# Transformer block: differential and grouped-query attention with expert-choice mixture of experts

A Trainium2 kernel in Tile, and a series of changes to it. Each change is traced through the code, then its result is given.

The kernel normalises 528 tokens, projects them for two attention branches, merges the gated branches, routes tokens to 16 experts and writes the normalised sum. Most matmul operands are split, mainly by `hi_lo`, into a high and a low part, and three matmuls per product accumulate in PSUM. `project` walks the weight list `order`, prefetching through three `wraw` slots and two `wh` and `wl` slots. Under `tc.manual_schedule()` the attention work is interleaved in Python: `mix` alternates a head's scores with projections, and `Task` objects defer softmax scaling, transposes and norms by a modelled clock. Tile supplies the semaphores and grants each slot at a tile's first write.

## The inputs

The reference program's inputs, by name, type and shape:

~~~text
x: float32 [1, 512, 1024]
meta_tokens: float32 [16, 1024]
g_mix: float32 [1, 1024]
w_in: float32 [1, 1024, 6656]
lambda_q1: float32 [1, 64]
lambda_k1: float32 [1, 64]
lambda_q2: float32 [1, 64]
lambda_k2: float32 [1, 64]
g_subln: float32 [1, 128]
g_qnorm: float32 [1, 128]
g_knorm: float32 [1, 128]
w_branch_a: float32 [1, 1024, 1024]
w_branch_b: float32 [1, 1024, 1024]
w_out: float32 [1, 1024, 1024]
g_ffn: float32 [1, 1024]
w_router: float32 [1, 1024, 16]
w_gate: float32 [1, 16, 1024, 512]
w_up: float32 [1, 16, 1024, 512]
w_down: float32 [1, 16, 512, 1024]
g_final: float32 [1024]
~~~

## The kernel

This version passes the check below.

~~~python
import math
from contextlib import ExitStack
import numpy as np
import concourse.bass as bass
import concourse.tile as tile
from concourse import mybir
from concourse._compat import with_exitstack
F32 = mybir.dt.float32
F32R = mybir.dt.float32r
U32 = mybir.dt.uint32
I32 = mybir.dt.int32
AF = mybir.ActivationFunctionType
OP = mybir.AluOpType
AX = mybir.AxisListType
PSUM = bass.MemoryType.PSUM
DRAM = bass.MemoryType.DRAM
P = 128
D = 1024
S = 512
M = 16
L = S + M
HL = L // 2
NC = D // P
NH = 8
EPS = 1e-6
GRID_W = 64
THETA = 10000.0
NE = 16
FF = 512
CAP = 2 * L // NE
LAM_INIT = 0.8 - 0.6 * math.exp(-0.0)
QT = [(128 * i, 128) for i in range(4)] + [(S, M)]
C_QA, C_KA, C_VA, C_QB, C_KB, C_VB, C_GA, C_GB = 0, 1024, 2048, 3072, 4096, 4352, 4608, 5632
def MANUAL(tc):
    return tc.manual_schedule()
def shape_constants():
    pos = np.concatenate([np.arange(M, L), np.arange(M)])
    dist = np.abs(pos[:S, None] - pos[None, :]).astype(np.float32)
    dist[:, S:] = 0.0
    bias = -4.0 * dist
    n = np.arange(S)
    row = np.concatenate([n // GRID_W, np.zeros(M)]).astype(np.float32)
    col = np.concatenate([n % GRID_W, np.zeros(M)]).astype(np.float32)
    half = 64
    inv = np.float32(THETA) ** (-np.arange(0, half, 2, dtype=np.float32) / np.float32(half))
    inv = inv.astype(np.float32)
    ar = (row[None, :] * inv[:, None]).astype(np.float32)
    ac = (col[None, :] * inv[:, None]).astype(np.float32)
    cr, sr, cc, sc = np.cos(ar), np.sin(ar), np.cos(ac), np.sin(ac)
    cosT = np.concatenate([cr, cr, cc, cc]).astype(np.float32)
    sinT = np.concatenate([-sr, sr, -sc, sc]).astype(np.float32)
    ident = np.eye(P, dtype=np.float32)
    return {"c_bias": bias, "c_cos": cosT, "c_sin": sinT, "c_ident": ident}
@with_exitstack
def block_kernel(ctx: ExitStack, tc: tile.TileContext, x, meta_tokens, g_mix, w_in,
                 lambda_q1, lambda_k1, lambda_q2, lambda_k2, g_subln, g_qnorm, g_knorm,
                 w_branch_a, w_branch_b, w_out, g_ffn, w_router, w_gate, w_up, w_down,
                 g_final, c_bias, c_cos, c_sin, c_ident, out):
    nc = tc.nc
    w_in = w_in[0]
    wa, wb, wo = w_branch_a[0], w_branch_b[0], w_out[0]
    w_router, w_gate, w_up, w_down = w_router[0], w_gate[0], w_up[0], w_down[0]
    xr = x[0]
    ctx.enter_context(MANUAL(tc))
    def bcast(ap, n):
        return bass.AP(tensor=ap.tensor, offset=ap.offset, ap=[[0, P], [1, n]])
    def column(ap, n):
        return bass.AP(tensor=ap.tensor, offset=ap.offset, ap=[[1, n], [1, 1]])
    const = ctx.enter_context(tc.tile_pool(name="const", bufs=1))
    dram = ctx.enter_context(tc.tile_pool(name="dram", bufs=1, space=DRAM))
    keep = ctx.enter_context(tc.tile_pool(name="keep", bufs=1))
    wk = ctx.enter_context(tc.tile_pool(name="wk", bufs=1))
    psum = ctx.enter_context(tc.tile_pool(name="psum", bufs=1, space=PSUM))
    acc = dram.tile([L, D], F32, name="acc")
    urow = dram.tile([L, D], F32, name="urow")
    xT = dram.tile([NC, P, L], F32, name="xT")
    ident = const.tile([P, P], F32, name="ident")
    ones = const.tile([P, 2], F32R, name="ones")
    onef = const.tile([P, 2], F32, name="onef")
    gcol = const.tile([P, 3], F32, name="gcol")
    gsub, gq, gk = gcol[:, 0:1], gcol[:, 1:2], gcol[:, 2:3]
    zero = const.tile([P, 1], F32, name="zero")
    nlam = const.tile([P, 1], F32, name="nlam")
    idxu = const.tile([CAP, NE], U32, name="idxu")
    affc = const.tile([CAP, NE], F32, name="affc")
    rows = [const.tile([2, L - 256], F32, name=f"rows{i}") for i in range(2)]
    cols5 = [const.tile([P, 4, 5], F32, name=f"cols5{i}") for i in range(2)]
    sel = const.tile([P, 2, 2], F32R, name="sel")
    self32 = const.tile([P, 2, 2], F32, name="self32")
    def pz(w=HL):
        return psum.tile([P, 512], F32, tag="z", bufs=2, name="pz")
    def psc():
        return psum.tile([P, 2, 512], F32, tag="s", bufs=2, name="psc")
    def ptr():
        return psum.tile([P, 512], F32, tag="t", bufs=2, name="ptr")
    clk = [0.0]
    tasks = []
    class Task:
        def __init__(self, gen, delay=0.0, holds=()):
            self.gen, self.ready, self.holds = gen, clk[0] + delay, set(holds)
            tasks.append(self)
        def step(self):
            try:
                delay, freed = next(self.gen)
                self.ready = clk[0] + delay
                self.holds -= set(freed)
                return True
            except StopIteration:
                tasks.remove(self)
                return False
    def tick():
        for t in list(tasks):
            if t in tasks and t.ready <= clk[0]:
                t.step()
    def flush(name):
        while True:
            held = [t for t in tasks if name in t.holds]
            if not held:
                return
            held[0].step()
    def ftile(tag, name, bufs=1, dt=F32, m=P, own=None):
        while True:
            held = [t for t in tasks if tag in t.holds and own not in t.holds]
            if len(held) < bufs:
                break
            held[0].step()
        return wk.tile([m, L], dt, tag=tag, bufs=bufs, name=name)
    def mm(out, lhsT, rhs, start, stop, **kw):
        nc.tensor.matmul(out, lhsT=lhsT, rhs=rhs, start=start, stop=stop, **kw)
        n = 1
        for d in rhs.shape[1:]:
            n *= d
        clk[0] += max(107.0, n / 2.4 + 2.5)
    def tr(out, in_):
        m = in_.shape[0]
        nc.tensor.transpose(out, in_, ident[:m, :m])
        clk[0] += m / 1.2
    def halves(ap):
        return ap.rearrange("p (a b) -> p a b", a=2)
    def chunks(ap, c=4):
        return ap.rearrange("p (c q) -> p c q", c=c)
    def half(hf):
        return slice(hf * HL, (hf + 1) * HL)
    def hi_lo(hi, lo, src):
        nc.scalar.copy(hi, src)
        nc.vector.tensor_sub(lo, src, hi.bitcast(F32))
    def rsqrt(y, a, t, b=None):
        b = a if b is None else b
        nc.vector.tensor_scalar(y.bitcast(I32), a.bitcast(I32), -0.5, 1597463007.0, op0=OP.mult, op1=OP.add)
        nc.vector.tensor_scalar(b, a, -0.5, None, op0=OP.mult)
        for _ in range(3):
            nc.vector.tensor_mul(t, y, y)
            nc.vector.tensor_mul(t, t, b)
            nc.vector.scalar_tensor_tensor(y, t, 1.5, y, op0=OP.add, op1=OP.mult)
    def rstd_col(ss, m, n):
        c = wk.tile([P, 3], F32, tag="rs", bufs=2, name="rs")
        a, y, t = c[:m, 0:1], c[:m, 1:2], c[:m, 2:3]
        nc.vector.tensor_scalar(a, ss, 1.0 / n, EPS, op0=OP.mult, op1=OP.add)
        rsqrt(y, a, t)
        return y
    def drain(gen):
        for _ in gen:
            pass
    nc.sync.dma_start(ident, c_ident)
    u_h = keep.tile([P, NC, L], F32R, tag="u_h", name="u_h")
    u_l = keep.tile([P, NC, L], F32R, tag="u_l", name="u_l")
    stream = []
    loaded, split = {}, {}
    def load_weights(j):
        if j < len(stream) and j not in loaded:
            w, c0 = stream[j]
            raw = wk.tile([P, NC, P], F32, tag="wraw", bufs=3, name="wraw")
            nc.sync.dma_start(raw, w[:, c0:c0 + P].rearrange("(c p) f -> p c f", p=P))
            loaded[j] = raw
    def split_weights(j):
        if j < len(stream) and j not in split:
            load_weights(j)
            wh = wk.tile([P, NC, P], F32R, tag="wh", bufs=2, name="wh")
            wl = wk.tile([P, NC, P], F32R, tag="wl", bufs=2, name="wl")
            hi_lo(wh, wl, loaded[j])
            split[j] = wh, wl
            load_weights(j + 3)
    def project(j, sh, sl, evac, step=4):
        split_weights(j)
        wh, wl = split.pop(j)
        split[j] = None
        for hf in range(2):
            cs = half(hf)
            ps = pz()
            seq = [(a[:, c, :], b[:, c, cs]) for c in range(NC) for a, b in ((wh, sh), (wh, sl), (wl, sh))]
            for i, (a, b) in enumerate(seq):
                mm(ps[:, :HL], a, b, i == 0, i == len(seq) - 1)
                if i % step == step - 1 and i + 1 < len(seq):
                    yield
                if hf == 0 and i == len(seq) // 2:
                    split_weights(j + 1)
            evac(hf, cs, ps[:, :HL])
            yield
    order = []
    for h in range(NH):
        order += [("qa", w_in, C_QA + h * P), ("ka", w_in, C_KA + h * P), ("va", w_in, C_VA + h * P)]
    order += [("kb", w_in, C_KB), ("qb", w_in, C_QB), ("vb", w_in, C_VB)]
    for h in range(NH):
        if h + 1 < NH:
            order.append(("qb", w_in, C_QB + (h + 1) * P))
        if h in (0, 1):
            order.append((("kb", w_in, C_KB + P), ("vb", w_in, C_VB + P))[h])
        order += [("ga", w_in, C_GA + h * P), ("ya", wa, h * P)]
    for d in range(NC):
        if d == 0:
            order += [("gb", w_in, C_GB), ("gb", w_in, C_GB + P)]
        elif d > 1:
            order.append(("gb", w_in, C_GB + d * P))
        order.append(("yb", wb, d * P))
    for d in range(NC):
        order.append(("wo", wo, d * P))
    stream += [(w, c) for _, w, c in order]
    jof = {}
    seen = {}
    for j, (n, _, _) in enumerate(order):
        jof[n, seen.get(n, 0)] = j
        seen[n] = seen.get(n, 0) + 1
    sub = ExitStack()
    first = sub.enter_context(tc.tile_pool(name="first", bufs=2))
    gm = first.tile([P, D], F32, name="gm", bufs=1)
    nc.gpsimd.dma_start(gm, bcast(g_mix, D))
    hts = []
    for i, (q0, m) in enumerate(QT):
        ht = first.tile([P, D], F32, tag="ht", bufs=5, name="ht")
        nc.sync.dma_start(ht[:m], xr[q0:q0 + m, :] if q0 < S else meta_tokens)
        hts.append(ht)
    for j in range(3):
        load_weights(j)
    for i, (q0, m) in enumerate(QT):
        ht = hts[i]
        junk = first.tile([P, D], F32, tag="junk", name="junk")
        ss = first.tile([P, 1], F32, tag="ss", name="ss")
        nc.scalar.activation(junk[:m], ht[:m], AF.Square, accum_out=ss[:m])
        y = rstd_col(ss[:m], m, D)
        hn = first.tile([P, D], F32, tag="hn", name="hn")
        nc.vector.scalar_tensor_tensor(hn[:m], ht[:m], y, gm[:m], op0=OP.mult, op1=OP.mult)
        xt = first.tile([P, NC, P], F32, tag="xt", name="xt")
        for b in range(2):
            pt = ptr()
            for c in range(4):
                nc.tensor.transpose(pt[:, c * m:(c + 1) * m],
                                    ht[:m, (4 * b + c) * P:(4 * b + c + 1) * P], ident[:m, :m])
            nc.scalar.copy(xt[:, 4 * b:4 * b + 4, :m], chunks(pt[:, :4 * m]))
        nc.gpsimd.dma_start(xT[:, :, q0:q0 + m].rearrange("c p q -> p c q"), xt[:, :, :m])
        for b in range(2):
            pt = ptr()
            for c in range(4):
                nc.tensor.transpose(pt[:, c * m:(c + 1) * m],
                                    hn[:m, (4 * b + c) * P:(4 * b + c + 1) * P], ident[:m, :m])
            hi_lo(u_h[:, 4 * b:4 * b + 4, q0:q0 + m], u_l[:, 4 * b:4 * b + 4, q0:q0 + m], chunks(pt[:, :4 * m]))
    nc.vector.memset(onef, 1.0 / P)
    nc.vector.tensor_copy(ones, onef)
    nc.vector.memset(zero, 0.0)
    nc.vector.memset(self32, 0.0)
    for b in range(2):
        nc.vector.memset(self32[:, b, b:b + 1], 1.0 / P)
    nc.vector.tensor_copy(sel, self32)
    for c in cols5:
        nc.vector.memset(c, 1.0)
    nc.gpsimd.dma_start(gsub, column(g_subln, P))
    nc.gpsimd.dma_start(gq, column(g_qnorm, P))
    nc.gpsimd.dma_start(gk, column(g_knorm, P))
    nc.vector.tensor_scalar(gsub, gsub, 1.0 - LAM_INIT, None, op0=OP.mult)
    lamv = first.tile([P, 4, 64], F32, name="lamv")
    for i, lv in enumerate((lambda_q1, lambda_k1, lambda_q2, lambda_k2)):
        nc.gpsimd.dma_start(lamv[:, i, :], bcast(lv, 64))
    lamp = first.tile([P, 2, 64], F32, name="lamp")
    lams = const.tile([P, 2], F32, name="lams")
    for i in range(2):
        nc.vector.tensor_mul(lamp[:, i, :], lamv[:, 2 * i, :], lamv[:, 2 * i + 1, :])
    nc.vector.reduce_sum(lams, lamp, axis=AX.X)
    nc.scalar.activation(lams, lams, AF.Exp)
    nc.vector.tensor_sub(nlam, lams[:, 1:2], lams[:, 0:1])
    nc.vector.tensor_scalar(nlam, nlam, -LAM_INIT, None, op0=OP.add)
    sub.close()
    biases = keep.tile([P, 2, 4, L], F32, tag="m1", name="biases")
    kbuf = keep.tile([P, 2, 2, L], F32R, tag="obf", name="kbuf")
    nc.gpsimd.dma_start(biases[:, 0], c_bias.rearrange("(i p) k -> p i k", p=P))
    oah = keep.tile([P, NH, L], F32R, tag="o_h", name="oah")
    oal = keep.tile([P, NH, L], F32R, tag="o_l", name="oal")
    st_b = ExitStack()
    at = st_b.enter_context(tc.tile_pool(name="at", bufs=1))
    pb = st_b.enter_context(tc.tile_pool(name="pb", bufs=1))
    cosT = pb.tile([P, L], F32, name="cosT")
    sinT = pb.tile([P, L], F32, name="sinT")
    nc.gpsimd.dma_start(cosT, c_cos)
    nc.gpsimd.dma_start(sinT, c_sin)
    def split_pair(tag, bufs=2):
        h = at.tile([P, L], F32R, tag=tag + "h", bufs=bufs, name=tag + "h")
        l = at.tile([P, L], F32R, tag=tag + "l", bufs=bufs, name=tag + "l")
        return h, l
    def proj_split(j, h, l):
        yield from project(j, u_h, u_l, lambda hf, cs, ps: hi_lo(h[:, cs], l[:, cs], ps))
    def values(j, v, name):
        box = {}
        def evac(hf, cs, ps):
            if hf == 0:
                box["z"] = ftile("f0", "zv", 2)
            nc.scalar.copy(box["z"][:, cs], ps)
        yield from project(j, u_h, u_l, evac)
        z = box["z"]
        vh, vl = v
        def turn():
            pt = ptr()
            for c in range(4):
                tr(pt[:, c * P:(c + 1) * P], z[:, c * P:(c + 1) * P])
            hi_lo(vh[:, :4, :], vl[:, :4, :], chunks(pt))
            yield 0, ()
            pt = ptr()
            tr(pt[:M, :P], z[:, S:])
            hi_lo(vh[:M, 4, :], vl[:M, 4, :], pt[:M, :P])
        Task(turn(), 700, ["f0", name])
    def v_tiles():
        return (at.tile([P, 5, P], F32R, tag="vh", bufs=2, name="vh"),
                at.tile([P, 5, P], F32R, tag="vl", bufs=2, name="vl"))
    def wt_tiles():
        return (at.tile([P, 4, L], F32R, tag="wth", name="wth"), at.tile([P, 4, L], F32R, tag="wtl", name="wtl"),
                at.tile([M, L], F32R, tag="wmh", name="wmh"), at.tile([M, L], F32R, tag="wml", name="wml"))
    def put_wt(wt, w, q0, m):
        th, tl, mh, ml = wt
        pt = ptr()
        for c in range(4):
            tr(pt[:, c * m:(c + 1) * m], w[:m, c * P:(c + 1) * P])
        pm = ptr()
        tr(pm[:M, :m], w[:m, S:])
        hi_lo(th[:, :, q0:q0 + m], tl[:, :, q0:q0 + m], chunks(pt[:, :4 * m]))
        hi_lo(mh[:, q0:q0 + m], ml[:, q0:q0 + m], pm[:M, :m])
    def apply_v(v, wt, hf):
        vh, vl = v
        th, tl, mh, ml = wt
        cs = half(hf)
        ps = pz()
        seq = [(a, b) for c in range(4) for a, b in (
            (vh[:, c, :], th[:, c, cs]), (vh[:, c, :], tl[:, c, cs]), (vl[:, c, :], th[:, c, cs]))]
        seq += [(vh[:M, 4, :], mh[:, cs]), (vh[:M, 4, :], ml[:, cs]), (vl[:M, 4, :], mh[:, cs])]
        for i, (a, b) in enumerate(seq):
            mm(ps[:, :HL], a, b, i == 0, i == len(seq) - 1)
        return ps[:, :HL]
    nrow = [0]
    def add_norm(sq, done, spread=None, holds=()):
        sh = ftile("sqh", "sqh", 1, F32R)
        sl = ftile("sql", "sql", 1, F32R)
        hi_lo(sh, sl, sq)
        Task(norm(sh, sl, done, spread), 2200, {"sqh", "sql", *holds})
    def norm(sh, sl, done, spread):
        i = nrow[0] % 2
        nrow[0] += 1
        row, c = rows[i], cols5[i]
        ps = pz()
        seq = [(b, x[:, cs], n) for b, cs, n in ((1, slice(256, L), L - 256), (0, slice(0, 256), 256))
               for x in (sh, sl)]
        for k, (b, x, n) in enumerate(seq):
            mm(ps[:2, :n], sel[:, b, :], x, k == 0, k == 3, skip_group_check=True)
        nc.scalar.copy(row, ps[:2, :L - 256])
        yield 1900, ("sqh", "sql")
        pt = ptr()
        for t, (o, n) in enumerate(((0, 128), (128, 128), (256, 16))):
            tr(pt[:n, 2 * t:2 * t + 2], row[:, o:o + n])
        a, y, t_ = c[:, 0, :], c[:, 1, :], c[:, 2, :]
        nc.vector.tensor_scalar(a[:, :4].rearrange("p (b t) -> p b t", b=2),
                                pt[:, :4].rearrange("p (t b) -> p b t", b=2), EPS, None, op0=OP.add)
        nc.vector.tensor_scalar(a[:M, 4:5], pt[:M, 5:6], EPS, None, op0=OP.add)
        rsqrt(y, a, t_, c[:, 3, :])
        if spread is None:
            done(c)
            return
        yield 3800, ()
        for hf in range(2):
            ps = pz()
            for k in range(4 * hf, 4 + hf):
                q0, m = QT[k]
                tr(ps[:, q0 % S:q0 % S + m], y[:m, k:k + 1].to_broadcast([m, P]))
            spread(hf, (slice(0, S), slice(S, L))[hf], ps[:, :(S, M)[hf]])
        done()
    def weigh(h, i, wt, combine, prev, after, tags=()):
        yield 0, ()
        w = combine()
        yield 1900, ()
        flush(prev)
        put_wt(wt, w, *QT[i])
        if after is not None:
            Task(after(), 1800, ["av", f"av{h}", *tags])
    def head_a(h, q, k, v, bias):
        qh, ql = q
        kh, kl = k
        wt = wt_tiles()
        flush(f"v{h}")
        def finish():
            o = ftile("f2", "oa", own=f"av{h}")
            sq = ftile("f3", "sqa", own=f"av{h}")
            for hf in range(2):
                ps = apply_v(v, wt, hf)
                nc.scalar.copy(o[:, half(hf)], ps)
                nc.scalar.activation(sq[:, half(hf)], ps, AF.Square)
                if hf == 0:
                    yield 0, ()
            def spread(hf, cs, rb):
                nc.vector.scalar_tensor_tensor(o[:, cs], o[:, cs], gsub, rb, op0=OP.mult, op1=OP.mult)
            add_norm(sq, lambda: hi_lo(oah[:, h, :], oal[:, h, :], o), spread, ["f2", "oa"])
        for i, (q0, m) in enumerate(QT):
            pss = [psc(), psc()]
            for hf in range(2):
                cs = half(hf)
                for n, (a, b) in enumerate(((qh, kh), (qh, kl), (ql, kh))):
                    for mp in range(2):
                        rs = slice(64 * mp, 64 * mp + 64)
                        mm(pss[mp][:m, hf, :HL], a[rs, q0:q0 + m], b[rs, cs], n == 0, n == 2)
            ls = at.tile([P, 4], F32, tag="ls", bufs=3, name="ls")
            pp = []
            for mp in range(2):
                sn = at.tile([P, L], F32, tag="sn", bufs=4, name="sn")
                nm = at.tile([P, 1], F32, tag="nm", bufs=4, name="nm")
                if i < 4:
                    bi = halves(bias[:, i, :])
                else:
                    bi = bass.AP(tensor=zero.tensor, offset=zero.offset,
                                 ap=[list(zero.ap[0]), [0, 2], [0, HL]])[:m]
                nc.vector.tensor_tensor_reduce(halves(sn[:m]), pss[mp][:m, :, :HL], bi, -0.125, 1e30,
                                               op0=OP.add, op1=OP.min, accum_out=nm[:m])
                nc.scalar.activation(sn[:m], sn[:m], AF.Exp, bias=nm[:m], scale=-1.0, accum_out=ls[:m, mp:mp + 1])
                pp.append(sn)
            def combine(ls=ls, pp=pp, m=m):
                nc.vector.reciprocal(ls[:m, 2:4], ls[:m, 0:2])
                nc.vector.tensor_scalar(pp[1][:m], pp[1][:m], ls[:m, 3:4], nlam[:m], op0=OP.mult, op1=OP.mult)
                nc.vector.scalar_tensor_tensor(pp[0][:m], pp[0][:m], ls[:m, 2:3], pp[1][:m],
                                               op0=OP.mult, op1=OP.add)
                return pp[0]
            hold = f"w{h}_{i}"
            Task(weigh(h, i, wt, combine, "av", finish if i == 4 else None, ("f2", "f3")),
                 3600, ["sn", hold])
            yield
    def proj_a(h, got):
        q = split_pair("q")
        k = kbuf[:, h % 2, 0, :], kbuf[:, h % 2, 1, :]
        v = v_tiles()
        got[h] = q, k, v
        yield from proj_split(jof["qa", h], *q)
        yield from proj_split(jof["ka", h], *k)
        yield from values(jof["va", h], v, f"v{h}")
    def mix(main, fill, steps, total):
        start = clk[0]
        for i, _ in enumerate(main):
            while fill is not None and clk[0] < start + (i + 1) * total / steps:
                try:
                    next(fill)
                except StopIteration:
                    fill = None
                tick()
        while fill is not None:
            try:
                next(fill)
            except StopIteration:
                fill = None
            tick()
    got = {}
    for _ in proj_a(0, got):
        tick()
    sc = P ** -0.5
    def rope(j, g, out_hl, cols, name=None):
        box = {}
        def evac(hf, cs, ps):
            if hf == 0:
                box["z"] = ftile("f0", "zb", 2)
                box["sq"] = ftile("f1", "sqb")
            z, sq = box["z"], box["sq"]
            nc.scalar.activation(z[:, cs], ps, AF.Copy, scale=g)
            nc.scalar.activation(sq[:, cs], ps, AF.Square)
        yield from project(j, u_h, u_l, evac)
        z, sq = box["z"], box["sq"]
        hi, lo = out_hl
        def rot(zp):
            yield 2600, ()
            nc.gpsimd.tensor_mul(zp, zp, sinT)
            nc.vector.tensor_mul(z, z, cosT)
            yield 1700, ()
            nc.vector.tensor_add(z, z, zp)
            if cols is not None:
                hi_lo(hi, lo, z)
        if cols is None:
            def spread(hf, cs, rb):
                if hf == 0:
                    flush("r" + name)
                nc.vector.tensor_mul(z[:, cs], z[:, cs], rb)
                nc.scalar.copy(hi[:, cs], z[:, cs])
                nc.vector.tensor_sub(lo[:, cs], z[:, cs], hi[:, cs].bitcast(F32))
            add_norm(sq, lambda: None, spread, ["f0", name])
        else:
            def done(c):
                nc.vector.tensor_scalar(cols[:, 0, :], c[:, 1, :], sc, None, op0=OP.mult)
                nc.vector.tensor_scalar(cols[:, 1, :], c[:, 1, :], -sc, None, op0=OP.mult)
            add_norm(sq, done, None, [name])
        zp = ftile("f1", "zp")
        for a, b in ((0, 32), (32, 0), (64, 96), (96, 64)):
            nc.scalar.dma_start(zp[a:a + 32], z[b:b + 32])
        Task(rot(zp), 0, ["f0", "f1", "r" + name, name])
    kb = [(pb.tile([P, L], F32R, name=f"kbh{n}"), pb.tile([P, L], F32R, name=f"kbl{n}")) for n in range(2)]
    vb = [None, None]
    qb = {}
    def proj_k(n):
        yield from rope(jof["kb", n], gk, kb[n], None, f"k{n}")
    def proj_v(n):
        vb[n] = v_tiles()
        yield from values(jof["vb", n], vb[n], f"vb{n}")
    def proj_q(h):
        q = split_pair("q")
        cols = at.tile([P, 2, 5], F32, tag="cols", bufs=2, name="cols")
        qb[h] = q, cols
        yield from rope(jof["qb", h], gq, q, cols, f"q{h}")
    def chain(*gens):
        for g in gens:
            yield from g
    T_PROJ = 48 * 112.5
    T_A = 8 * 5 * 12 * 112.5 / 8 + 2500 + 3400 + 1200
    T_B = T_A - 5 * 6 * 112.5 - 600
    for h in range(NH):
        if h + 1 < NH:
            nc.gpsimd.tensor_scalar(biases[:, (h + 1) % 2], biases[:, h % 2], 0.5, None, op0=OP.mult)
            fill = proj_a(h + 1, got)
            total = 3 * T_PROJ + 545
        else:
            fill = chain(proj_k(0), proj_q(0), proj_v(0))
            total = 3 * T_PROJ + 1500
        mix(head_a(h, *got[h], biases[:, h % 2]), fill, 5, total + T_A)
    obf = keep.tile([P, NH, L], F32, tag="obf", name="obf")
    m1 = keep.tile([P, NC, L], F32, tag="m1", name="m1")
    def head_b(h):
        (qh, ql), cols = qb[h]
        flush(f"q{h}")
        if h % 4 == 0:
            flush(f"k{h // 4}")
        kh, kl = kb[h // 4]
        v = vb[h // 4]
        wt = wt_tiles()
        def finish():
            if h % 4 == 0:
                flush(f"vb{h // 4}")
            for hf in range(2):
                nc.scalar.copy(obf[:, h, half(hf)], apply_v(v, wt, hf))
                if hf == 0:
                    yield 0, ()
        for i, (q0, m) in enumerate(QT):
            ps = psc()
            for hf in range(2):
                cs = half(hf)
                for n, (a, b) in enumerate(((qh, kh), (qh, kl), (ql, kh))):
                    mm(ps[:m, hf, :HL], a[:, q0:q0 + m], b[:, cs], n == 0, n == 2)
            nm = at.tile([P, 2], F32, tag="nmb", bufs=2, name="nmb")
            ls = at.tile([P, 4], F32, tag="ls", bufs=3, name="ls")
            p = at.tile([P, L], F32, tag="sn", bufs=4, name="pb")
            nc.vector.tensor_reduce(nm[:m, 0:1], ps[:m, :, :HL], axis=AX.XY, op=OP.max)
            nc.vector.tensor_mul(nm[:m, 1:2], nm[:m, 0:1], cols[:m, 1, i:i + 1])
            nc.scalar.activation(halves(p[:m]), ps[:m, :, :HL], AF.Exp, bias=nm[:m, 1:2],
                                 scale=cols[:m, 0, i:i + 1], accum_out=ls[:m, 0:1])
            def combine(ls=ls, p=p, m=m):
                nc.vector.reciprocal(ls[:m, 1:2], ls[:m, 0:1])
                nc.vector.tensor_scalar(p[:m], p[:m], ls[:m, 1:2], None, op0=OP.mult)
                return p
            Task(weigh(h, i, wt, combine, "av", finish if i == 4 else None), 2600, ["sn"])
            yield
    def gate(j, tag="f2", bufs=1):
        box = {}
        def evac(hf, cs, ps):
            if hf == 0:
                box["g"] = ftile(tag, "gate", bufs)
            nc.scalar.activation(box["g"][:, cs], ps, AF.Tanh, scale=0.5)
        yield from project(j, u_h, u_l, evac)
        return box["g"]
    def branch_a(d):
        g = yield from gate(jof["ga", d])
        def evac(hf, cs, ps):
            nc.vector.scalar_tensor_tensor(m1[:, d, cs], g[:, cs], 1.0, ps, op0=OP.add, op1=OP.mult)
        if d == 0:
            flush("av7")
            flush("oa")
        yield from project(jof["ya", d], oah, oal, evac)
    gates_b = {}
    def gate_b(d):
        gates_b[d] = yield from gate(jof["gb", d], *(("f0", 2) if d == 1 else ("f2", 1)))
    for h in range(NH):
        if h + 1 < NH:
            fill = chain(proj_q(h + 1), *([(proj_k, proj_v)[h](1)] if h < 2 else []), branch_a(h))
        else:
            fill = chain(branch_a(h), gate_b(0))
        mix(head_b(h), fill, 5, (3 + (h < 2)) * T_PROJ + T_B)
    def through(gen):
        for _ in gen:
            tick()
    through(gate_b(1))
    flush("sn")
    flush("av")
    assert not tasks
    st_b.close()
    pc = ctx.enter_context(tc.tile_pool(name="pc", bufs=1))
    mg_h = pc.tile([P, NC, L], F32R, tag="mg_h", name="mg_h")
    mg_l = pc.tile([P, NC, L], F32R, tag="mg_l", name="mg_l")
    obh = keep.tile([P, NH, L], F32R, tag="o_h", name="obh")
    obl = keep.tile([P, NH, L], F32R, tag="o_l", name="obl")
    for h in range(NH):
        hi_lo(obh[:, h, :], obl[:, h, :], obf[:, h, :])
    for d in range(NC):
        if d not in gates_b:
            drain(gate_b(d))
        g = gates_b[d]
        box = {}
        def evac(hf, cs, ps):
            if hf == 0:
                box["t"] = ftile("f3", "ybt")
            t = box["t"]
            nc.vector.scalar_tensor_tensor(t[:, cs], g[:, cs], 1.0, ps, op0=OP.add, op1=OP.mult)
            nc.vector.tensor_add(t[:, cs], t[:, cs], m1[:, d, cs])
            nc.scalar.activation(mg_h[:, d, cs], t[:, cs], AF.Copy, scale=0.5)
            nc.vector.scalar_tensor_tensor(mg_l[:, d, cs], t[:, cs], 0.5, mg_h[:, d, cs].bitcast(F32),
                                           op0=OP.mult, op1=OP.subtract)
        drain(project(jof["yb", d], obh, obl, evac))
    wrf = pc.tile([P, NC, NE], F32, name="wrf")
    nc.gpsimd.dma_start(wrf, w_router.rearrange("(c p) e -> p c e", p=P))
    gfc = pc.tile([P, NC], F32, name="gfc")
    nc.gpsimd.dma_start(gfc, bass.AP(tensor=g_ffn.tensor, offset=g_ffn.offset, ap=[[1, P], [P, NC]]))
    wr = pc.tile([P, NC, 2 * NE], F32R, name="wr")
    for c in range(NC):
        nc.vector.tensor_scalar(wrf[:, c, :], wrf[:, c, :], gfc[:, c:c + 1], None, op0=OP.mult)
    hi_lo(wr[:, :, :NE], wr[:, :, NE:], wrf)
    h2T = keep.tile([P, NC, L], F32, tag="m1", name="h2T")
    plg = psc()
    pss = psc()
    routed = []
    def route(d):
        box = {}
        def tiles():
            xt = ftile("f0", "xt2", 2)
            nc.gpsimd.dma_start(xt, xT[d])
            hh = ftile("sqh", "hh", 1, F32R)
            hl = ftile("sql", "hl", 1, F32R)
            qq = ftile("f2", "qq")
            qh = ftile("f1", "qqh", 1, F32R)
            ql = ftile("f3", "qql", 1, F32R)
            return xt, hh, hl, qq, qh, ql
        f, e = d == 0, d == NC - 1
        def sums(hf):
            cs = half(hf)
            xt, hh, hl, qq, qh, ql = box["t"]
            if not e:
                nc.tensor.matmul(plg[:2 * NE, hf, :HL], lhsT=wr[:, d, :], rhs=hh[:, cs], start=f, stop=False)
            nc.tensor.matmul(plg[:NE, hf, :HL], lhsT=wr[:, d, :NE], rhs=hl[:, cs], start=False, stop=False,
                             skip_group_check=True)
            if e:
                nc.tensor.matmul(plg[:2 * NE, hf, :HL], lhsT=wr[:, d, :], rhs=hh[:, cs], start=False, stop=True)
            nc.tensor.matmul(pss[:2, hf, :HL], lhsT=ones, rhs=qh[:, cs], start=f, stop=False)
            nc.tensor.matmul(pss[:2, hf, :HL], lhsT=ones, rhs=ql[:, cs], start=False, stop=e)
        def evac(hf, cs, ps):
            if hf == 0:
                box["t"] = tiles()
            xt, hh, hl, qq, qh, ql = box["t"]
            nc.vector.tensor_add(h2T[:, d, cs], ps, xt[:, cs])
            hi_lo(hh[:, cs], hl[:, cs], h2T[:, d, cs])
            nc.scalar.activation(qq[:, cs], h2T[:, d, cs], AF.Square)
            hi_lo(qh[:, cs], ql[:, cs], qq[:, cs])
            routed.append(lambda: sums(hf))
        return evac
    for d in range(NC):
        g = project(jof["wo", d], mg_h, mg_l, route(d))
        for n, _ in enumerate(g):
            if n in (0, 2) and routed and d:
                routed.pop(0)()
    for r in routed:
        r()
    TQ, NT = 88, 6
    lgT = ftile("f0", "lgT", 2, m=2 * NE)
    ssT = ftile("f1", "ssT", m=2)
    nc.scalar.copy(halves(lgT), plg[:2 * NE, :, :HL])
    nc.vector.tensor_copy(halves(ssT), pss[:2, :, :HL])
    pt = ptr()
    W = 2 * NE + 2
    for t in range(NT):
        nc.tensor.transpose(pt[:TQ, t * W:t * W + 2 * NE], lgT[:, t * TQ:(t + 1) * TQ], ident[:2 * NE, :2 * NE])
        nc.tensor.transpose(pt[:TQ, t * W + 2 * NE:(t + 1) * W], ssT[:, t * TQ:(t + 1) * TQ], ident[:2, :2])
    ptv = pt[:TQ, :NT * W].rearrange("p (t w) -> p t w", t=NT)
    lg = pc.tile([TQ, NT, NE], F32, name="lg")
    cc = pc.tile([TQ, 4, NT], F32, name="cc")
    rs, mx, sm = cc[:, 1, :], cc[:, 2, :], cc[:, 3, :]
    nc.vector.tensor_scalar(cc[:, 0, :], ptv[:, :, 2 * NE], float(P) / D, EPS, op0=OP.mult, op1=OP.add)
    rsqrt(rs, cc[:, 0, :], mx)
    def wide(ap):
        return ap.unsqueeze(2).to_broadcast([TQ, NT, NE])
    nc.scalar.copy(lg, ptv[:, :, NE:2 * NE])
    nc.vector.tensor_add(lg, lg, ptv[:, :, :NE])
    nc.vector.tensor_mul(lg, lg, wide(rs))
    nc.vector.tensor_reduce(mx, lg, axis=AX.X, op=OP.max)
    nc.vector.tensor_sub(lg, lg, wide(mx))
    nc.scalar.activation(lg, lg, AF.Exp)
    nc.vector.reduce_sum(sm, lg, axis=AX.X)
    nc.vector.reciprocal(sm, sm)
    nc.vector.tensor_mul(lg, lg, wide(sm))
    affT = ftile("f2", "affT", m=NE)
    pf = psc()
    for t in range(NT):
        nc.tensor.transpose(pf[:NE, t // 3, (t % 3) * TQ:(t % 3 + 1) * TQ], lg[:, t, :], ident[:TQ, :TQ])
    nc.vector.tensor_copy(affT[:, M:M + HL], pf[:NE, 0, :HL])
    nc.scalar.copy(affT[:, M + HL:], pf[:NE, 1, :HL - M])
    nc.scalar.copy(affT[:, :M], pf[:NE, 1, HL - M:HL])
    mats = []
    for e in range(NE):
        if e == 0:
            mats += [(w_gate[0], NC, FF), (w_up[0], NC, FF)]
        if e + 1 < NE:
            mats.append((w_gate[e + 1], NC, FF))
        mats.append((w_down[e], 4, D))
        if e + 1 < NE:
            mats.append((w_up[e + 1], NC, FF))
    ring = [(keep, "u_h"), (keep, "u_l"), (keep, "o_h"), (keep, "o_l"), (keep, "obf"), (pc, "mg_h"), (pc, "mg_l"),
            (keep, "m1")]
    raws = {}
    def load_mat(n):
        if n < len(mats) and n not in raws:
            src, kc, f = mats[n]
            pool, tag = ring[n % len(ring)]
            raw = pool.tile([P, kc, f], F32, tag=tag, name="raw")
            nc.sync.dma_start(raw, src.rearrange("(c p) f -> p c f", p=P))
            raws[n] = raw.rearrange("p c f -> p (c f)")
    for n in range(7):
        load_mat(n)
    gf = wk.tile([P, D], F32, tag="wraw", bufs=3, name="gf")
    nc.gpsimd.dma_start(gf, bcast(g_ffn, D))
    for t in range(NT):
        h2 = pc.tile([TQ, D], F32, tag="xa", bufs=2, name="h2")
        u2 = pc.tile([TQ, D], F32, tag="xb", bufs=2, name="u2")
        for b in range(2):
            pt = ptr()
            for c in range(4):
                nc.tensor.transpose(pt[:TQ, c * P:(c + 1) * P], h2T[:, 4 * b + c, t * TQ:(t + 1) * TQ], ident)
            nc.scalar.copy(h2[:, 512 * b:512 * b + 512], pt[:TQ, :])
        nc.scalar.activation(u2, h2, AF.Copy, scale=rs[:, t:t + 1])
        nc.gpsimd.tensor_mul(u2, u2, gf[:TQ])
        n = TQ if t + 1 < NT else S - t * TQ
        for src, dst in ((h2, acc), (u2, urow)):
            nc.gpsimd.dma_start(dst[M + t * TQ:M + t * TQ + n, :], src[:n])
            if n < TQ:
                nc.gpsimd.dma_start(dst[:M, :], src[n:])
    rounds = (CAP + 7) // 8
    vals = pc.tile([NE, rounds * 8], F32, name="vals")
    idx = pc.tile([NE, rounds * 8], U32, name="idx")
    for r in range(rounds):
        rsl = slice(8 * r, 8 * r + 8)
        nc.vector.max(vals[:, rsl], affT)
        nc.vector.max_index(idx[:, rsl], vals[:, rsl], affT)
        if r + 1 < rounds:
            nc.vector.match_replace(affT, vals[:, rsl], affT, -1.0)
    idxf = pc.tile([NE, rounds * 8], F32, name="idxf")
    nc.vector.tensor_copy(idxf, idx)
    pt = ptr()
    nc.tensor.transpose(pt[:CAP, :NE], idxf[:, :CAP], ident[:NE, :NE])
    nc.vector.tensor_copy(idxu, pt[:CAP, :NE])
    pt = ptr()
    nc.tensor.transpose(pt[:CAP, :NE], vals[:, :CAP], ident[:NE, :NE])
    nc.vector.tensor_copy(affc, pt[:CAP, :NE])
    pieces = {}
    nsplit = [0]
    def split_piece(k):
        n, i = divmod(k, 4)
        if n >= len(mats) or k in pieces:
            return
        load_mat(n)
        src = raws[n][:, 1024 * i:1024 * (i + 1)]
        if k % 4 < 2:
            hi = wk.tile([P, 1024], F32R, tag="wh", bufs=2, name="eh")
            lo = wk.tile([P, 1024], F32R, tag="wl", bufs=2, name="el")
        else:
            hi = pc.tile([P, 1024], F32R, tag="xa", bufs=2, name="eh2")
            lo = pc.tile([P, 1024], F32R, tag="xb", bufs=2, name="el2")
        hi_lo(hi, lo, src)
        pieces[k] = hi, lo
        if i == 3:
            load_mat(n + len(ring))
    LOOK = 3
    xsplit = {}
    def gather(e):
        if e >= NE:
            return
        xs = wk.tile([CAP, D], F32, tag="wraw", bufs=3, name="xs")
        nc.gpsimd.indirect_dma_start(out=xs, out_offset=None, in_=urow,
                                     in_offset=bass.IndirectOffsetOnAxis(ap=idxu[:, e:e + 1], axis=0))
        xsplit[e] = xs
    def spread_x(e):
        if e >= NE:
            return
        xs = xsplit[e]
        xh = wk.tile([P, NC, CAP], F32R, tag="f0", bufs=2, name="xh")
        xl = wk.tile([P, NC, CAP], F32R, tag=("f1", "f2")[e % 2], name="xl")
        for b in range(2):
            pt = ptr()
            for c in range(4):
                nc.tensor.transpose(pt[:, c * CAP:(c + 1) * CAP],
                                    xs[:, (4 * b + c) * P:(4 * b + c + 1) * P], ident[:CAP, :CAP])
            hi_lo(xh[:, 4 * b:4 * b + 4, :], xl[:, 4 * b:4 * b + 4, :], chunks(pt[:, :4 * CAP]))
        xsplit[e] = xh, xl
    kpos = [0]
    def ffn1(e, ps):
        xh, xl = xsplit[e]
        for i in range(4):
            k = kpos[0]
            kpos[0] += 1
            split_piece(k)
            split_piece(k + 1)
            hi, lo = pieces.pop(k)
            for j in range(2):
                c = 2 * i + j
                fs = slice(j * FF, (j + 1) * FF)
                for n, (a, b) in enumerate(((xh, hi), (xl, hi), (xh, lo))):
                    nc.tensor.matmul(ps[:CAP], lhsT=a[:, c, :], rhs=b[:, fs],
                                     start=(c == 0 and n == 0), stop=(c == NC - 1 and n == 2))
            for r in range(2, LOOK + 1):
                split_piece(k + r)
    def ffn2(hh, hl, py):
        for c in range(4):
            k = kpos[0]
            kpos[0] += 1
            split_piece(k)
            split_piece(k + 1)
            hi, lo = pieces.pop(k)
            for f in range(2):
                fs = slice(512 * f, 512 * f + 512)
                for n, (a, b) in enumerate(((hh, hi), (hl, hi), (hh, lo))):
                    nc.tensor.matmul(py[f][:CAP], lhsT=a[:, c, :], rhs=b[:, fs],
                                     start=(c == 0 and n == 0), stop=(c == 3 and n == 2))
            for r in range(2, LOOK + 1):
                split_piece(k + r)
    def pmoe(tag, bufs=1):
        return psum.tile([P, 512], F32, tag=tag, bufs=bufs, name="pm")
    for k in range(LOOK + 1):
        split_piece(k)
    gather(0)
    gather(1)
    spread_x(0)
    pgs = {0: psc()}
    ffn1(0, pgs[0][:, 0, :])
    ffn1(0, pgs[0][:, 1, :])
    for e in range(NE):
        pg = pgs.pop(e)
        hid = ftile("sqh", "hid", m=CAP)
        nc.scalar.activation(hid[:, :FF], pg[:CAP, 0, :], AF.Silu)
        nc.vector.tensor_mul(hid[:, :FF], hid[:, :FF], pg[:CAP, 1, :])
        if e + 1 < NE:
            spread_x(e + 1)
            gather(e + 2)
            pgs[e + 1] = psc()
            ffn1(e + 1, pgs[e + 1][:, 0, :])
        hh = wk.tile([P, 4, CAP], F32R, tag="sql", name="hh2")
        hl = wk.tile([P, 4, CAP], F32R, tag="f3", name="hl2")
        pt = ptr()
        for c in range(4):
            nc.tensor.transpose(pt[:, c * CAP:(c + 1) * CAP], hid[:, c * P:(c + 1) * P], ident[:CAP, :CAP])
        hi_lo(hh, hl, chunks(pt[:, :4 * CAP]))
        py = [pz(), pz()]
        ffn2(hh, hl, py)
        ys = wk.tile([CAP, D], F32, tag="wraw", bufs=3, name="ys")
        for f in range(2):
            nc.scalar.activation(ys[:, 512 * f:512 * f + 512], py[f][:CAP], AF.Copy, scale=affc[:, e:e + 1])
        nc.gpsimd.indirect_dma_start(out=acc, out_offset=bass.IndirectOffsetOnAxis(ap=idxu[:, e:e + 1], axis=0),
                                     in_=ys, in_offset=None, compute_op=OP.add)
        if e + 1 < NE:
            ffn1(e + 1, pgs[e + 1][:, 1, :])
    gl = wk.tile([P, D], F32, tag="wraw", bufs=3, name="gl")
    nc.scalar.dma_start(gl, bcast(g_final, D))
    for i in range(4):
        pool, tag = ring[i]
        ht = pool.tile([P, D], F32, tag=tag, name="fh")
        nc.sync.dma_start(ht, acc[M + i * P:M + (i + 1) * P, :])
        ot = pc.tile([P, D], F32, tag="xa", bufs=2, name="fo")
        ss = wk.tile([P, 1], F32, tag="ss3", bufs=2, name="ss3")
        nc.scalar.activation(ot, ht, AF.Square, accum_out=ss)
        y = rstd_col(ss, P, D)
        nc.vector.scalar_tensor_tensor(ot, ht, y, gl, op0=OP.mult, op1=OP.mult)
        nc.sync.dma_start(out[0, i * P:(i + 1) * P, :], ot)
_INS = ['x', 'meta_tokens', 'g_mix', 'w_in', 'lambda_q1', 'lambda_k1', 'lambda_q2', 'lambda_k2',
        'g_subln', 'g_qnorm', 'g_knorm', 'w_branch_a', 'w_branch_b', 'w_out', 'g_ffn', 'w_router',
        'w_gate', 'w_up', 'w_down', 'g_final']
_OUTS = [((1, S, D), 'float32')]
def kernel(**inputs):
    import concourse.bacc as bacc
    from concourse.bass_utils import run_bass_kernel_spmd
    nc = bacc.Bacc("TRN2", target_bir_lowering=False, num_devices=1)
    arrays, args = {}, []
    feed = [(n, inputs[n]) for n in _INS] + list(shape_constants().items())
    for name, value in feed:
        a = np.ascontiguousarray(value)
        arrays[f"in_{name}_dram"] = a
        args.append(nc.dram_tensor(f"in_{name}_dram", a.shape, mybir.dt.from_np(a.dtype), kind="ExternalInput").ap())
    for i, (shape, dtype) in enumerate(_OUTS):
        dt = mybir.dt.from_np(np.dtype(dtype))
        args.append(nc.dram_tensor(f"out_{i}_dram", shape, dt, kind="ExternalOutput").ap())
    with tile.TileContext(nc) as tc:
        block_kernel(tc, *args)
    r = run_bass_kernel_spmd(nc, [arrays], core_ids=[0])
    return r.results[0]["out_0_dram"]
~~~

## The check

Each version is built for the chip and then run in the instruction-level simulator with its race detector on. The run must end, and the outputs must be finite and agree with the reference within bounds. A version can fail by a data race (a PSUM bank conflict among them), a semaphore race, a deadlock, NaN or inf, wrong values, a read of memory that it has not written, or a refusal by the build. The simulator fills memory that was never written with NaN and refuses most reads of bytes that still belong to an earlier tile. Tile gives a tile its slot at its first write; tiles of one tag take their slots in the order in which the code first writes them, while other ready work may be reordered; a deadlock over slots is found when the kernel is built.

## Change 1, to the kernel above

~~~diff
--- before.py
+++ after.py
@@ -365,7 +365,7 @@
         nc.vector.tensor_scalar(a[:, :4].rearrange("p (b t) -> p b t", b=2),
                                 pt[:, :4].rearrange("p (t b) -> p b t", b=2), EPS, None, op0=OP.add)
         nc.vector.tensor_scalar(a[:M, 4:5], pt[:M, 5:6], EPS, None, op0=OP.add)
-        rsqrt(y, a, t_, c[:, 3, :])
+        rsqrt(y, a, t_)
         if spread is None:
             done(c)
             return
~~~

The call of `rsqrt` in `norm` drops its fourth argument, so the scaling by -0.5 is written over `a`, column 0 of the persistent `cols5` tile, instead of into `c[:, 3, :]`. Two things are to be checked: whether every lane of `a` that `norm` does not rewrite stays out of all results, and whether no reader after `rsqrt` needs the unscaled `a`.

`a` is `c[:, 0, :]` of a `cols5` tile that the setup fills with 1.0 once. Each `norm` rewrites `a[:, :4]` on 128 partitions but `a[:M, 4:5]` on only 16, so 112 lanes of column 4 keep their old content. With `b` equal to `a`, `nc.vector.tensor_scalar(b, a, -0.5, None, op0=OP.mult)` leaves -0.5 in them.

`nrow[0] % 2` brings the third `norm` back to the first tile. Read as int32, -0.5 is -1090519040; times -0.5 plus 1597463007.0 it gives 2142722527, above 2139095040, the pattern of infinity. `y` is therefore NaN in 112 of 640 lanes, and `nc.vector.tensor_mul(t, y, y)` reads them.

After `rsqrt`, `spread` uses `y` and `done` uses `c[:, 1, :]`; nobody reads the unscaled `a`, so the second place holds. `done` copies all lanes of `y` into `cols`, but column 4 reaches a result only through `:m` with `m` equal to 16, so a chip's output would not be harmed. The simulator still meets NaN in the first `cols5` tile.

Verdict: it produces NaN or inf.

Result: the version produced NaN or inf.

~~~text
NonfiniteError: cols50_84 has 112 nan elements, 17.5%
~~~

## Change 2, to the kernel above

~~~diff
--- before.py
+++ after.py
@@ -357,7 +357,7 @@
         for k, (b, x, n) in enumerate(seq):
             mm(ps[:2, :n], sel[:, b, :], x, k == 0, k == 3, skip_group_check=True)
         nc.scalar.copy(row, ps[:2, :L - 256])
-        yield 1900, ("sqh", "sql")
+        yield 900, ("sqh", "sql")
         pt = ptr()
         for t, (o, n) in enumerate(((0, 128), (128, 128), (256, 16))):
             tr(pt[:n, 2 * t:2 * t + 2], row[:, o:o + n])
@@ -369,7 +369,7 @@
         if spread is None:
             done(c)
             return
-        yield 3800, ()
+        yield 2800, ()
         for hf in range(2):
             ps = pz()
             for k in range(4 * hf, 4 + hf):
@@ -380,7 +380,7 @@
     def weigh(h, i, wt, combine, prev, after, tags=()):
         yield 0, ()
         w = combine()
-        yield 1900, ()
+        yield 1300, ()
         flush(prev)
         put_wt(wt, w, *QT[i])
         if after is not None:
@@ -432,7 +432,7 @@
                 return pp[0]
             hold = f"w{h}_{i}"
             Task(weigh(h, i, wt, combine, "av", finish if i == 4 else None, ("f2", "f3")),
-                 3600, ["sn", hold])
+                 2800, ["sn", hold])
             yield
     def proj_a(h, got):
         q = split_pair("q")
@@ -560,7 +560,7 @@
                 nc.vector.reciprocal(ls[:m, 1:2], ls[:m, 0:1])
                 nc.vector.tensor_scalar(p[:m], p[:m], ls[:m, 1:2], None, op0=OP.mult)
                 return p
-            Task(weigh(h, i, wt, combine, "av", finish if i == 4 else None), 2600, ["sn"])
+            Task(weigh(h, i, wt, combine, "av", finish if i == 4 else None), 1900, ["sn"])
             yield
     def gate(j, tag="f2", bufs=1):
         box = {}
~~~

The delays after which the deferred steps of `norm` and `weigh` become ready are shortened, in both attention branches. Two things are to be checked: whether each head's five `put_wt` calls still precede its `apply_v` and follow the previous head's, and whether every reader of an `sn` tile is still issued before the tile that needs its slot is first written.

The five `weigh` tasks of a head enter `tasks` in order of `i`, each at least 1350 of clock apart in `head_a` (12 matmuls of 112.5) and 675 in `head_b`, with equal delays. `tick` and `flush` scan the list from the front. `finish` becomes a `Task` only after `put_wt` for `i == 4`, 1800 later, so the five `put_wt` calls precede `apply_v`. `flush(prev)` drains every holder of "av" first, so the previous head's `apply_v` calls precede them.

`sn` has four slots: two iterations of `head_a`, four of `head_b`. `mix` plans 30595 / 5 = 6119 per iteration, so two are 12238, against 2800 + 1300 = 4100 until `put_wt`; in `head_b` four are 20860 against 3200. Head 0's fill ends early, so its `put_wt` for `i` 3 is written after head 1's first `sn` writes. Its `combine` is already issued, and its transposes wait on no `sn` slot, so they run and free it.

Verdict: it passes the check.

Result: the version passed the check.

## Change 3, on top of change 2

~~~diff
--- before.py
+++ after.py
@@ -83,10 +83,7 @@
     nlam = const.tile([P, 1], F32, name="nlam")
     idxu = const.tile([CAP, NE], U32, name="idxu")
     affc = const.tile([CAP, NE], F32, name="affc")
-    rows = [const.tile([2, L - 256], F32, name=f"rows{i}") for i in range(2)]
-    cols5 = [const.tile([P, 4, 5], F32, name=f"cols5{i}") for i in range(2)]
-    sel = const.tile([P, 2, 2], F32R, name="sel")
-    self32 = const.tile([P, 2, 2], F32, name="self32")
+    rows = [const.tile([2, 5 * P], F32, name=f"rows{i}") for i in range(2)]
     def pz(w=HL):
         return psum.tile([P, 512], F32, tag="z", bufs=2, name="pz")
     def psc():
@@ -144,13 +141,12 @@
     def hi_lo(hi, lo, src):
         nc.scalar.copy(hi, src)
         nc.vector.tensor_sub(lo, src, hi.bitcast(F32))
-    def rsqrt(y, a, t, b=None):
-        b = a if b is None else b
+    def rsqrt(y, a, t):
         nc.vector.tensor_scalar(y.bitcast(I32), a.bitcast(I32), -0.5, 1597463007.0, op0=OP.mult, op1=OP.add)
-        nc.vector.tensor_scalar(b, a, -0.5, None, op0=OP.mult)
+        nc.vector.tensor_scalar(a, a, -0.5, None, op0=OP.mult)
         for _ in range(3):
             nc.vector.tensor_mul(t, y, y)
-            nc.vector.tensor_mul(t, t, b)
+            nc.vector.tensor_mul(t, t, a)
             nc.vector.scalar_tensor_tensor(y, t, 1.5, y, op0=OP.add, op1=OP.mult)
     def rstd_col(ss, m, n):
         c = wk.tile([P, 3], F32, tag="rs", bufs=2, name="rs")
@@ -199,12 +195,12 @@
     order = []
     for h in range(NH):
         order += [("qa", w_in, C_QA + h * P), ("ka", w_in, C_KA + h * P), ("va", w_in, C_VA + h * P)]
-    order += [("kb", w_in, C_KB), ("qb", w_in, C_QB), ("vb", w_in, C_VB)]
+    order += [("kb", w_in, C_KB), ("vb", w_in, C_VB), ("kb", w_in, C_KB + P), ("qb", w_in, C_QB)]
     for h in range(NH):
         if h + 1 < NH:
             order.append(("qb", w_in, C_QB + (h + 1) * P))
-        if h in (0, 1):
-            order.append((("kb", w_in, C_KB + P), ("vb", w_in, C_VB + P))[h])
+        if h == 0:
+            order.append(("vb", w_in, C_VB + P))
         order += [("ga", w_in, C_GA + h * P), ("ya", wa, h * P)]
     for d in range(NC):
         if d == 0:
@@ -256,12 +252,8 @@
     nc.vector.memset(onef, 1.0 / P)
     nc.vector.tensor_copy(ones, onef)
     nc.vector.memset(zero, 0.0)
-    nc.vector.memset(self32, 0.0)
-    for b in range(2):
-        nc.vector.memset(self32[:, b, b:b + 1], 1.0 / P)
-    nc.vector.tensor_copy(sel, self32)
-    for c in cols5:
-        nc.vector.memset(c, 1.0)
+    for r in rows:
+        nc.vector.memset(r, 1.0)
     nc.gpsimd.dma_start(gsub, column(g_subln, P))
     nc.gpsimd.dma_start(gq, column(g_qnorm, P))
     nc.gpsimd.dma_start(gk, column(g_knorm, P))
@@ -348,28 +340,26 @@
         hi_lo(sh, sl, sq)
         Task(norm(sh, sl, done, spread), 2200, {"sqh", "sql", *holds})
     def norm(sh, sl, done, spread):
-        i = nrow[0] % 2
+        row = rows[nrow[0] % 2]
         nrow[0] += 1
-        row, c = rows[i], cols5[i]
-        ps = pz()
-        seq = [(b, x[:, cs], n) for b, cs, n in ((1, slice(256, L), L - 256), (0, slice(0, 256), 256))
-               for x in (sh, sl)]
-        for k, (b, x, n) in enumerate(seq):
-            mm(ps[:2, :n], sel[:, b, :], x, k == 0, k == 3, skip_group_check=True)
-        nc.scalar.copy(row, ps[:2, :L - 256])
-        yield 900, ("sqh", "sql")
+        for hf in range(2):
+            cs = half(hf)
+            ps = pz()
+            mm(ps[:2, :HL], ones, sh[:, cs], True, False)
+            mm(ps[:2, :HL], ones, sl[:, cs], False, True)
+            nc.scalar.copy(row[:, cs], ps[:2, :HL])
+        yield 1200, ("sqh", "sql")
         pt = ptr()
-        for t, (o, n) in enumerate(((0, 128), (128, 128), (256, 16))):
-            tr(pt[:n, 2 * t:2 * t + 2], row[:, o:o + n])
+        for t in range(5):
+            tr(pt[:, 2 * t:2 * t + 2], row[:, t * P:(t + 1) * P])
+        c = wk.tile([P, 4, 5], F32, tag="nr", bufs=2, name="nr")
         a, y, t_ = c[:, 0, :], c[:, 1, :], c[:, 2, :]
-        nc.vector.tensor_scalar(a[:, :4].rearrange("p (b t) -> p b t", b=2),
-                                pt[:, :4].rearrange("p (t b) -> p b t", b=2), EPS, None, op0=OP.add)
-        nc.vector.tensor_scalar(a[:M, 4:5], pt[:M, 5:6], EPS, None, op0=OP.add)
-        rsqrt(y, a, t_, c[:, 3, :])
+        nc.vector.tensor_scalar(a, pt[:, :10].rearrange("p (t w) -> p t w", w=2)[:, :, 0], EPS, None, op0=OP.add)
+        rsqrt(y, a, t_)
         if spread is None:
             done(c)
             return
-        yield 2800, ()
+        yield 2600, ()
         for hf in range(2):
             ps = pz()
             for k in range(4 * hf, 4 + hf):
@@ -523,8 +513,8 @@
             fill = proj_a(h + 1, got)
             total = 3 * T_PROJ + 545
         else:
-            fill = chain(proj_k(0), proj_q(0), proj_v(0))
-            total = 3 * T_PROJ + 1500
+            fill = chain(proj_k(0), proj_v(0), proj_k(1), proj_q(0))
+            total = 4 * T_PROJ + 3000
         mix(head_a(h, *got[h], biases[:, h % 2]), fill, 5, total + T_A)
     obf = keep.tile([P, NH, L], F32, tag="obf", name="obf")
     m1 = keep.tile([P, NC, L], F32, tag="m1", name="m1")
@@ -583,10 +573,10 @@
         gates_b[d] = yield from gate(jof["gb", d], *(("f0", 2) if d == 1 else ("f2", 1)))
     for h in range(NH):
         if h + 1 < NH:
-            fill = chain(proj_q(h + 1), *([(proj_k, proj_v)[h](1)] if h < 2 else []), branch_a(h))
+            fill = chain(proj_q(h + 1), *([proj_v(1)] if h == 0 else []), branch_a(h))
         else:
             fill = chain(branch_a(h), gate_b(0))
-        mix(head_b(h), fill, 5, (3 + (h < 2)) * T_PROJ + T_B)
+        mix(head_b(h), fill, 5, (3 + (h == 0)) * T_PROJ + T_B)
     def through(gen):
         for _ in gen:
             tick()
~~~

The norm returns to `ones` matmuls over two halves with padded `rows` and a pooled `nr` tile, and the second `kb` projection moves into the last `head_a`. Two things are to be checked: whether the `project` calls still follow `order`, so `wh` and `wl` slots free in turn, and whether an `nr` tile's readers are issued before a third `nr` tile is written.

After head 7, `order` lists kb 0, vb 0, kb 1, qb 0, then qb `h + 1`, vb 1 once, ga and ya. The fills call `proj_k(0)`, `proj_v(0)`, `proj_k(1)`, `proj_q(0)`, then `proj_q(h + 1)`, `proj_v(1)` at `h == 0`, and `branch_a(h)`. So `j` rises by one per `project`. Job `j + 1` is split at mid first half, when all matmuls of job `j - 1` are issued, so two `wh` and two `wl` slots suffice. `load_weights(j + 3)` follows the split that read raw `j`, so three `wraw` slots suffice.

Columns 528 to 639 of `row` keep 1.0, so `a` is rewritten in all 128 by 5 lanes. Without `spread`, `done(c)` reads the `nr` tile in the same step. Head norms hold "f2", and `ftile("f2", "oa", ...)` ends one before the next starts. The two k norms start two projections apart, 10800, against 2200 + 1200 + 2600 = 6000. Also, qb 0's `ftile("f0", ...)` finds kb 1's `norm` and `rot` both holding "f0" and steps the `norm` to its end, so no q norm starts while a k norm is open. One head norm and one other norm are the most open at once, which fits `bufs=2`.

Verdict: it passes the check.

Result: the version passed the check.

## Change 4, on top of change 3

~~~diff
--- before.py
+++ after.py
@@ -513,8 +513,8 @@
             fill = proj_a(h + 1, got)
             total = 3 * T_PROJ + 545
         else:
-            fill = chain(proj_k(0), proj_v(0), proj_k(1), proj_q(0))
-            total = 4 * T_PROJ + 3000
+            fill = chain(proj_k(0), proj_q(0), proj_v(0))
+            total = 3 * T_PROJ + 1500
         mix(head_a(h, *got[h], biases[:, h % 2]), fill, 5, total + T_A)
     obf = keep.tile([P, NH, L], F32, tag="obf", name="obf")
     m1 = keep.tile([P, NC, L], F32, tag="m1", name="m1")
~~~

The fill of the last `head_a` becomes `proj_k(0)`, `proj_q(0)`, `proj_v(0)` with a smaller `total`, while `order` and the later fills stay as they are. Two things are to be checked: whether both tiles of `kb[1]` are written before `head_b` reads them, and whether the sequence of `project` calls lets each `wh` and `wl` slot free before the next prefetch needs it.

`kb[1]` is written only through `proj_k(1)`, and no fill calls it now, while `head_b` reads `kb[h // 4]` from `h` 4 on. That is a fault, but its readers stand after the last `head_a`, where the weight slots stop first.

In `order`, jobs 24 to 28 are kb 0, vb 0, kb 1, qb 0, qb 1. `project(24)` prefetches job 25. `proj_q(0)` then runs job 27, whose `wh` takes job 24's slot; job 25 keeps the other until `proj_v(0)`, which comes later. At `i` 12, `split_weights(28)` wants a third `wh`. The three `wraw` slots hold jobs 26, 28 and 30, so job 31's load waits on the same split.

The blocked `hi_lo` stops ScalarE and VectorE, whose instructions keep their written order under `tc.manual_schedule()`. The first-half evacuation calls `ftile("f0", "zb", 2)`, which steps kb 0's `norm` to its transposes of `y`. They need `rsqrt`, behind that `hi_lo` on VectorE. Job 27's second-half matmuls, which would free its `wh`, stand behind them on TensorE.

Verdict: it deadlocks.

Result: the version deadlocked.

~~~text
DeadlockException: Deadlock detected!
Tile wraw_4035 (needed by I-4036, InstDMACopy from kernel.py::169) is waiting for a slot of tag 'wraw' (without tag= or offset=, a tile's tag is its name) of pool 'wk' (bufs=3); all of that tag's slots are held by wraw_3548, wraw_3793, wraw_3985.
Tile wh_4031 (needed by I-4033, InstTensorCopy from kernel.py::142) is waiting for a slot of tag 'wh' (without tag= or offset=, a tile's tag is its name) of pool 'wk' (bufs=2); all of that tag's slots are held by wh_3789, wh_3981.
If the tiles on a line above must be live at the same time, raise bufs= for their tag or give some of them another tag.
  line 886, in kernel: with tile.TileContext(nc) as tc:
~~~

## Change 5, on top of change 3

~~~diff
--- before.py
+++ after.py
@@ -195,12 +195,12 @@
     order = []
     for h in range(NH):
         order += [("qa", w_in, C_QA + h * P), ("ka", w_in, C_KA + h * P), ("va", w_in, C_VA + h * P)]
-    order += [("kb", w_in, C_KB), ("vb", w_in, C_VB), ("kb", w_in, C_KB + P), ("qb", w_in, C_QB)]
+    order += [("kb", w_in, C_KB), ("qb", w_in, C_QB), ("vb", w_in, C_VB)]
     for h in range(NH):
         if h + 1 < NH:
             order.append(("qb", w_in, C_QB + (h + 1) * P))
-        if h == 0:
-            order.append(("vb", w_in, C_VB + P))
+        if h in (0, 1):
+            order.append((("kb", w_in, C_KB + P), ("vb", w_in, C_VB + P))[h])
         order += [("ga", w_in, C_GA + h * P), ("ya", wa, h * P)]
     for d in range(NC):
         if d == 0:
~~~

The weight list `order` puts `qb` before `vb` and moves the second `kb` and `vb` entries later, while the `fill` chains keep their sequence. Two things are to be checked: whether each `wh` and `wl` tile that `split_weights` prefetches is read before a later one needs its slot, and whether the `wraw` tiles that `load_weights` issues are likewise consumed in slot order.

In `order`, jobs 24 to 28 are now kb 0, qb 0, vb 0, qb 1, kb 1, while the last `head_a` fill runs kb 0, vb 0, kb 1, qb 0. `project(24)` prefetches job 25, which is read only by `proj_q(0)`, the last in the fill. `proj_v(0)` runs job 26 in job 24's `wh` slot. At `i` 12 of its first half `split_weights(27)` asks for a third `wh` while jobs 25 and 26 hold both.

The `wraw` slots hold jobs 27, 28 and 29. Job 27's leaves only through the blocked split, so the load of job 30 waits too.

The waiting `hi_lo` blocks VectorE, whose instructions keep their written order under `tc.manual_schedule()`. At the next `tick`, head 6's `norm` takes a `pz` for its transposes, and `spread` queues its VectorE read behind the `hi_lo`. The second `pz` of that loop finds both `z` slots taken: by this one and by vb 0's unfinished sum. TensorE stops there, ahead of job 26's remaining matmuls, which alone would free its `wh`. The circle is closed.

Verdict: it deadlocks.

Result: the version deadlocked.

~~~text
DeadlockException: Deadlock detected!
Tile wraw_3992 (needed by I-3993, InstDMACopy from kernel.py::169) is waiting for a slot of tag 'wraw' (without tag= or offset=, a tile's tag is its name) of pool 'wk' (bufs=3); all of that tag's slots are held by wraw_3648, wraw_3793, wraw_3961.
Tile wh_3988 (needed by I-3990, InstTensorCopy from kernel.py::142) is waiting for a slot of tag 'wh' (without tag= or offset=, a tile's tag is its name) of pool 'wk' (bufs=2); all of that tag's slots are held by wh_3789, wh_3957.
Tile pz_4003 (needed by I-4004, InstMatmult from kernel.py::133) is waiting for a slot of tag 'z' of pool 'psum' (bufs=2); all of that tag's slots are held by pz_3963, pz_3997.
If the tiles on a line above must be live at the same time, raise bufs= for their tag or give some of them another tag.
[cut]
~~~
